# A change to a kernel

A Trainium2 kernel in raw Bass. Each change is traced through the code before it is run; then its result is given, and at the end why.

## The inputs

From the reference program:

~~~python
D_MODEL = 1024
BATCH = 1
SEQ = 512
DEPTH = 2
GRID_W = 64
CTX_LEN = 256
HEAD_DIM = 64
MIX_HALF = D_MODEL // 2
N_MOD = 9
D_FF = ((8 * D_MODEL // 3 + 127) // 128) * 128
EPS = 1e-6
ROPE_THETA = 10000.0
NEG = -1e30
N_EVEN = (DEPTH + 1) // 2
N_ODD = DEPTH // 2
A_HEADS = MIX_HALF // HEAD_DIM
A_KV_HEADS = A_HEADS // 4
WINDOW = 128
A_BLOCK = 128
A_W = A_HEADS * HEAD_DIM
A_KV = A_KV_HEADS * HEAD_DIM
B_GROUPS = MIX_HALF // HEAD_DIM
B_CHUNK = 128
B_W = B_GROUPS * HEAD_DIM
EVEN_SPLIT = [A_W, A_W + A_KV, A_W + 2 * A_KV, A_W + 2 * A_KV + B_W]
EVEN_IN = A_W + 2 * A_KV + 2 * B_W
EVEN_MIX = A_W + B_W
POOL_WINDOWS = (2, 4, 8, 16)
C_GROUPS = len(POOL_WINDOWS)
C_W = MIX_HALF
C_GROUP_W = C_W // C_GROUPS
D_HEADS = MIX_HALF // HEAD_DIM
D_W = D_HEADS * HEAD_DIM
NA_ROWS = 8
NA_COLS = 16
ODD_SPLIT = [C_W, C_W + D_W, C_W + 2 * D_W]
ODD_IN = C_W + 3 * D_W
ODD_MIX = C_W + D_W
DEPTH_2 = 1
HEAD_DIM_2 = 128
DN_HEADS = D_MODEL // 256
CONV_WIDTH = 4
CHUNK = 64
def setup_inputs(seed=0):
    out = dict(first_inputs(seed))
    for name, value in second_inputs(seed + 1).items():
        if name != "x":
            out[name + "_2"] = value
    return out
def setup_inputs(seed=0):
    import zlib
    import numpy as np
    out = dict(_drawn_inputs(seed))
    spreads = {}
    factors = {'ctx': 2.836,
     'a_q_gain': 8.0,
     'a_k_gain': 8.0,
     'a_sink': 8.0,
     'b_v_gain': 7.67,
     'b_bias': 3.44,
     'c_scale': 2.851,
     'd_q_gain': 8.0,
     'd_k_gain': 8.0,
     'd_rpb': 8.0,
     'norm_w_2': 5.685,
     'dn_dt_bias_2': 8.0,
     'dn_norm_w_2': 8.0,
     'q_norm_w_2': 8.0,
     'k_norm_w_2': 8.0}
    for name, (base, spread) in spreads.items():
        noise = np.random.default_rng([zlib.crc32(name.encode()), seed]).standard_normal(out[name].shape)
        drawn = base * np.exp(spread * noise) if base else spread * noise
        out[name] = jnp.asarray(drawn.astype(out[name].dtype))
    for name, factor in factors.items():
        out[name] = (out[name] * factor).astype(out[name].dtype)
    return out
~~~

## The kernel

This version passes the check below. Parts that the changes do not touch are left out, as marked.

~~~python
import concourse.bass as bass
from concourse import mybir
import numpy as np
from contextlib import ExitStack
P = 128
D = 1024
KD = D // P
TX, TC = 512, 256
T = TX + TC
DFF = 2816
NJ = DFF // P
JA = 11
# ... lines 13 to 17 left out
NBA = 8
class Steps:
    def __init__(self, sem, order):
        self.sem, self.order = sem, list(order)
    def at(self, tile, name):
        return tile // 2 * len(self.order) + self.order.index((tile % 2, name)) + 1
class Stage:
    def __init__(self, name, tiles, chunks, tokens, head=0, loop=True):
        self.name, self.tiles, self.chunks, self.tokens = name, tiles, chunks, tokens
        self.head = head
        self.loops = (tiles - 1 - head) // 4 if tiles >= 12 and loop else 0
# ... lines 29 to 46 left out
        s.first = n
        n += s.tiles
    return stages
def build(nc, t):
    f32, f32r = mybir.dt.float32, mybir.dt.float32r
    ALU, ACT, AX = mybir.AluOpType, mybir.ActivationFunctionType, mybir.AxisListType
    STAGES = plan()
    ST = {s.name: s for s in STAGES}
# ... lines 55 to 57 left out
    with ctx:
# ... lines 59 to 63 left out
        def sb(name, at, shape, dt=f32):
# ... lines 65 to 68 left out
        ZH_AT = region(words(KD, T))
        ZL_AT = region(words(KD, T))
# ... lines 71 to 75 left out
        SCR_AT = region(words(4, T))
        def small(name, shape, dt=f32):
            return sb(name, region(words(*shape)), shape, dt)
        h = sb("h", H_AT, [KD, T])
        zh = sb("zh", ZH_AT, [KD, T], f32r)
        zl = sb("zl", ZL_AT, [KD, T], f32r)
# ... lines 82 to 84 left out
        scr = sb("scr", SCR_AT, [4, T])
        ident = small("ident", [P])
        ones = small("ones", [P])
        sel64 = small("sel64", [38])
        sel128 = small("sel128", [38])
        perm_a = small("perm_a", [P])
        perm_b = small("perm_b", [P])
        mod = small("mod", [2, NMOD, KD, 2])
        amul = small("amul", [2, 3, KD, 2])
        ngain = small("ngain", [2, 3, KD])
        eps_c = small("eps_c", [4])
# ... lines 96 to 102 stand in the diff
        rinv = small("rinv", [4])
        dncol = small("dncol", [13, 16])
        psum = ctx.enter_context(nc.psum_tensor("psum", [P, 4096], f32))
        assert place["at"] <= nc.sbuf_usable_end, place["at"]
# ... lines 107 to 134 left out
        PADP = TX + 16
# ... lines 136 to 142 left out
        dz = sb("dz", d2, [4, TX])
# ... lines 144 to 155 left out
        wbah = sb("wbah", SCR_AT + words(9, P) + words(48 + 64), [KD, NBA], f32r)
        wbal = sb("wbal", SCR_AT + words(9, P) + words(48 + 128), [KD, NBA], f32r)
# ... lines 158 to 164 left out
        dsq = sb("dsq", d3, [2, TX])
        drr = sb("drr", d3 + words(2, TX), [2, TX])
# ... lines 167 to 170 left out
        sx = sb("sx", sw, [9, TX])
        s2 = sw + words(9, TX)
        svt = sb("svt", s2, [3, 4, P])
        sw_s = sb("sw_s", s2 + words(12, P), [2, 1280])
        sw_pt = sb("sw_pt", s2 + words(12, P) + words(2, 1280), [2, 1280])
# ... lines 176 to 186 left out
        def S(name):
            if name not in made:
                made[name] = ctx.enter_context(nc.semaphore(name))
            return made[name]
        raw_loaded = [S(f"raw_loaded{c}") for c in range(4)]
        w_hi, w_lo, tile_done, drained = S("w_hi"), S("w_lo"), S("tile_done"), S("drained")
# ... lines 193 to 202 left out
        def all_drained(stage):
            return stage.first + stage.tiles + 4
# ... lines 205 to 207 left out
        def segs(tokens):
            return [(0, TX)] if tokens == TX else [(0, TX), (TX, T)]
# ... lines 210 to 224 left out
        def run_tiles(eng, stage, one, done=0):
# ... lines 226 to 234 left out
        def split_hi(act, n, c, i):
# ... lines 236 to 245 left out
            nc.scalar.activation(wh[:, c % 2, 0:w], raw[:, c % 4, 0:w], ACT.Copy).then_inc(w_hi, 1)
        def split_lo(dve, n, c, i):
            if i is None and n >= NTILES:
                return
            w = STAGE_OF[c if i is not None else n].chunks * P
# ... lines 251 to 257 stand in the diff
                        last = nc.tensor.matmul(
                            psum[:, (c % 4) * 1024 + s:(c % 4) * 1024 + e],
                            w[:, c % 2, q * P:(q + 1) * P], x[:, q, s:e],
                            start=(q == 0 and j == 0), stop=(q == stage.chunks - 1 and j == 2))
                return last
            def weights(n):
                pe.wait_ge(w_lo, lo_ready(n))
                pe.wait_ge(drained, psum_free(n))
            def one(n, k, c, i):
                weights(n)
# ... lines 268 to 273 stand in the diff
                    weights(n)
                for q in range(stage.chunks):
                    chunk_ready(q)
                    for n in pair:
                        last = chunk(n, q)
                        if q == stage.chunks - 1:
                            last.then_inc(tile_done, 1)
            run_tiles(pe, stage, one, done=2 if chunk_ready else 0)
        def act_tiles(act, stage, use=None, early=False):
            def one(n, k, c, i):
                if not (early and i is None and k == 0):
                    split_hi(act, n + 1, c + 1, i)
                if use:
                    use(n, k, c, i)
            run_tiles(act, stage, one)
        def dve_tiles(dve, stage, use, early=False):
# ... lines 290 to 294 left out
        def drain_to(dve, stage, dst, lead=0, early=False, then=None):
            def use(n, k, c, i):
                dve.wait_ge(tile_done, sum_ready(n))
                o = dst[:, bass.ds(k, 1), lead:lead + stage.tokens] if i is not None else \
                    dst[:, k:k + 1, lead:lead + stage.tokens]
                a = psum[:, (c % 4) * 1024:(c % 4) * 1024 + stage.tokens].rearrange("p (a n) -> p a n", a=1)
                nc.vector.tensor_copy(o, a).then_inc(drained, 1)
                if then:
                    then(n, k)
            dve_tiles(dve, stage, use, early)
        def drain_residual(dve, stage, gate, norm=None):
            def use(n, k, c, i):
# ... lines 307 to 315 left out
                last.then_inc(drained, 1)
                if norm is not None and k >= 1:
                    add_squares(dve, norm, k - 1, stage.tokens)
            dve_tiles(dve, stage, use)
            if norm is not None:
# ... lines 321 to 328 stand in the diff
            nc.scalar.activation(scr[:, c % 2, 0:tokens], h[:, c, 0:tokens], ACT.Square).then_inc(n_sq, 1)
        def squares_of(act, k, stage):
            def use(n, c, _, i):
                act.wait_ge(drained, n + 5)
                square(act, k, c, stage.tokens)
            return use
        def add_squares(dve, k, c, tokens):
            dve.wait_ge(n_sq, KD * k + c + 1)
            s = scr[:, SQ_ALL, 0:tokens]
            if c == 0:
                nc.vector.tensor_copy(s, scr[:, 0, 0:tokens]).then_inc(n_add, 1)
            else:
                dve.wait_ge(n_add, KD * k + c)
# ... lines 342 to 354 stand in the diff
                for g, (s, e) in enumerate(segs(tokens)):
                    last = nc.scalar.activation(scr[:, c % 2, s:e], scr[:, c % 2, s:e], ACT.Identity,
                                                bias=bias(c, g), scale=scale(c, g))
                last.then_inc(n_zf, 1)
# ... lines 359 to 371 stand in the diff
                dve.wait_ge(n_hi, KD * k + c + 1)
                nc.vector.tensor_tensor(zl[:, c, 0:tokens], scr[:, c % 2, 0:tokens],
                                        zh[:, c, 0:tokens], ALU.subtract).then_inc(n_z, 1)
# ... lines 375 to 377 left out
        def after_norm(pe, k):
            return lambda q: pe.wait_ge(n_z, KD * k + q + 1)
# ... lines 380 to 400 left out
        def ffn_act(act, f):
# ... lines 402 to 405 left out
            for up, down, pairs in ffn_parts(f):
# ... lines 407 to 411 left out
                first = pairs == f * NJ
                act_tiles(act, up, silu, early=first)
                act_tiles(act, down, None if first else squares_of(act, k + 1, down))
        def ffn_dve(dve, f):
# ... lines 416 to 419 left out
            for up, down, pairs in ffn_parts(f):
                first = pairs == f * NJ
                def hidden(n, j, c, i):
# ... lines 423 to 435 left out
                    nc.vector.tensor_tensor(p, scr[:, b:b + 1, 0:tok],
                                            acc(c, tok).rearrange("p (a n) -> p a n", a=1),
                                            ALU.mult).then_inc(drained, 2)
                    dve.wait_ge(drained, n + 5)
# ... lines 440 to 450 left out
        def link(eng, name, ins):
            chain[name] = chain.get(name, 0) + 1
            ins.then_inc(S(name + "_chain"), 1)
            eng.wait_ge(S(name + "_chain"), chain[name])
# ... lines 455 to 466 left out
        def start_sp(sp):
            for dst, src in first_loads:
                sp.dma_start(dst[:], t[src]).then_inc(first_in, 16)
# ... lines 470 to 473 left out
        def start_pool(pool):
            for dst, src in const_loads:
                pool.dma_start(dst[:], t[src]).then_inc(consts, 16)
# ... lines 477 to 509 left out
        def start_act(act):
            act.wait_ge(first_in, 16 * len(first_loads))
            nc.scalar.activation(scc[:], csc[:], ACT.Silu).then_inc(silu_c, 1)
            for i in range(NADA):
# ... lines 514 to 516 left out
                nc.scalar.activation(adarow[0:2, i % 2, :], psum[0:2, i % 4 * 512:i % 4 * 512 + 512],
                                     ACT.Copy).then_inc(ada_row, 1)
# ... lines 519 to 522 left out
        def start_dve(dve):
# ... lines 524 to 539 left out
            for layer in range(2):
                for s in range(3):
                    nc.vector.scalar_tensor_tensor(amul[:, layer, s], mod[:, layer, 3 * s + 1], 1.0,
                                                   bc(ngain[:, layer, s, :], [P, KD, 2]), ALU.add, ALU.mult)
                    if s != 1:
                        nc.vector.tensor_scalar(mod[:, layer, 3 * s + 2], mod[:, layer, 3 * s + 2], 0.5,
                                                None, ALU.mult)
            link(dve, "dve", nc.vector.tensor_copy(nmx[:, 0:1], eps_c[:, 0:1]))
# ... lines 548 to 586 stand in the diff
            def rotate(it):
                if it.rope is None:
                    return
# ... lines 590 to 626 stand in the diff
            def rope(it):
                if it.rope is None:
                    return
# ... lines 630 to 654 stand in the diff
            if it.r + (it.rope is not None):
                eng.wait_ge(hn_f, it.r + (it.rope is not None))
        scr_sq, scr_rr = scr[:, 0:2, :], scr[:, 2:4, :]
        rope_a = (perm_a, ropea[:, 0, :], ropea[:, 1, :])
        group("even", [Item(ev[:, m, :], T, cols[:, (AQ if m < 4 else AK):(AQ if m < 4 else AK) + 1],
                            rope_a) for m in range(6)] +
              [Item(ev[:, 11 + m, :], T, cols[:, BV + m:BV + m + 1], None) for m in range(4)],
              64, 1.0 / 64, scr_sq, scr_rr)
        group("odd", [Item(okv[:, m, :], T, cols[:, DK:DK + 1], None) for m in range(4)] +
# ... lines 664 to 670 stand in the diff
        for hd in range(4):
# ... lines 672 to 678 stand in the diff
        class Unit:
            def __init__(self, keys, segs, vals, out, scale, s, pt, c0=0, sink=None, before=None):
                self.keys, self.segs, self.vals, self.out, self.scale = keys, segs, vals, out, scale
                self.s, self.pt, self.c0, self.sink, self.before = s, pt, c0, sink, before
        units = {}
        total = {"u": 0}
# ... lines 685 to 718 left out
        def att_act(act, name):
            us = units[name]
            for i in range(len(us) + 2):
                if 1 <= i <= len(us):
# ... lines 723 to 726 left out
                    nc.scalar.activation(u.pt[:, u.u % 2, 0:len(u.vals) * P],
                                         psum[:, PT0:PT0 + len(u.vals) * P], ACT.Copy).then_inc(at_pc, 1)
# ... lines 729 to 737 left out
                if i >= 2 and len(us[i - 2].out) == 3:
# ... lines 739 to 741 left out
                    nc.scalar.activation(u.out[1], psum[r, O0 + u.u % 2 * 512:O0 + u.u % 2 * 512 + P],
                                         ACT.Copy).then_inc(at_hi, 1)
# ... lines 744 to 798 left out
        def ev_units():
            us = []
            for hd in range(8):
# ... lines 802 to 808 left out
                for n in range(6):
                    s = slice(n * P, (n + 1) * P)
                    out = (r, zh[r, hd // 2, s], zl[r, hd // 2, s])
                    if n < 4:
# ... lines 813 to 820 left out
                        us.append(Unit(keys=keys, c0=c0, segs=[(c0, w, ev_mask[:, c0:c0 + w])],
                                            scale=0.125, vals=[val(x) for x in tiles], sink=sink,
                                            out=out, s=ev_s, pt=ev_pt))
                    else:
                        us.append(Unit(keys=[(q[:, s], k[:, TX:T], 0, 256)], segs=[(0, 256, None)],
                                            scale=0.125, vals=[val(4), val(5)], sink=sink, out=out,
# ... lines 827 to 917 left out
        def od_units():
            us = []
            for hd in range(8):
                r = slice(hd % 2 * 64, hd % 2 * 64 + 64)
                m = hd // 2
                for n in range(4):
# ... lines 924 to 930 left out
                    us.append(Unit(keys=[(q, okv[r, m, 0:TX], 0, TX), (q, okv[r, m, TX:T], TX, TC)],
                                        segs=[(0, TX, nbias[:, hd % 2, off:off + TX]), (TX, TC, None)],
                                        scale=0.125, before=before, s=od_s, pt=od_pt,
# ... lines 934 to 939 left out
        def odd_pool(pool):
            pool.wait_ge(n_z, KD * 5)
            pool.wait_ge(tile_done, sum_ready(OX.first - 1))
# ... lines 943 to 948 left out
        def odd_pe(pe):
# ... lines 950 to 952 left out
            pe.wait_ge(drained, all_drained(OKV))
# ... lines 954 to 972 left out
        def odd_act(act):
# ... lines 974 to 977 left out
            for g in range(4):
                act.wait_ge(pool_mm, g + 1)
                nc.scalar.activation(zh[:, g, 0:TX], psum[:, g * 512:g * 512 + TX], ACT.Copy,
                                     scale=cols[:, CS + g:CS + g + 1]).then_inc(pool_hi, 1)
# ... lines 982 to 985 left out
        def odd_dve(dve):
            split_lo(dve, OX.first + 1, OX.first + 1, None)
            norm_dve(dve, 4, T)
            drain_to(dve, OX, ox, early=True)
            dve.wait_ge(drained, all_drained(OX))
            for j in range(3):
                link(dve, "dve", nc.vector.memset(pa[:, j, :], 0.0))
            def pool_group(n, g):
# ... lines 994 to 999 left out
                src, n = 0, PADP
                for level in range(g + 1):
# ... lines 1002 to 1005 left out
                    src = dst
                mean = pa[:, src, 8 - w // 2:8 - w // 2 + TX]
                link(dve, "dve", nc.vector.tensor_tensor(mean, mean, pcnt[:, g, :], ALU.mult))
                nc.vector.tensor_tensor(ox[:, g, :], mean, ox[:, g, :], ALU.subtract).then_inc(pool_in, 1)
                dve.wait_ge(pool_in, g + 1)
            drain_to(dve, OKV, okv, then=pool_group)
# ... lines 1012 to 1015 left out
            def pool_out(g):
                dve.wait_ge(pool_hi, g + 1)
                nc.vector.scalar_tensor_tensor(zl[:, g, 0:TX], psum[:, g * 512:g * 512 + TX],
                                               cols[:, CS + g:CS + g + 1], zh[:, g, 0:TX],
                                               ALU.mult, ALU.subtract).then_inc(pool_lo, 1)
# ... lines 1021 to 1024 left out
            drain_residual(dve, OO, lambda c, g: mod[:, 1, 5, c, g:g + 1], 5)
        DI, DZ = ST["dn_in"], ST["dn_z"]
        dn_loaded, conv_d, conv_s, ba_mm, ba_w, z_silu, gates_d, dn_fin, dn_hi, dn_lo = [S(x) for x in
# ... lines 1028 to 1034 stand in the diff
        LV = range(1, 6)
        pe_n = ([(s, x) for s in (0, 1) for x in ("col", "row", "kk", "tm")] + [(0, "ut"), (1, "ut")] +
                [(s, f"{x}{lv}") for lv in LV for x in ("x", "tu") for s in (0, 1)] + [(0, "uw"), (1, "uw")] +
# ... lines 1038 to 1049 left out
        def bank(b, n=512):
# ... lines 1051 to 1059 left out
        def waiter(eng):
            return lambda steps, name, a: eng.wait_ge(steps.sem, steps.at(a, name))
# ... lines 1062 to 1209 left out
        def dn_pair_dve(dve, pair):
# ... lines 1211 to 1213 left out
            def done(ins, name, a):
                ins.then_inc(dd.sem, 1)
                dve.wait_ge(dd.sem, dd.at(a, name))
# ... lines 1217 to 1220 left out
            for a in pair:
# ... lines 1222 to 1238 left out
                tt(buf["qe"][:], dn[:, 0:4, tok], buf["wt"][:], ALU.mult).then_inc(dd.sem, 1)
# ... lines 1240 to 1247 left out
                tt(buf["ke"][:], bank4(5), bc(dncol[:, sm + 1, 4:8], full), ALU.mult).then_inc(dd.sem, 1)
                link(dve, "dve", tt(buf["uc"][:], buf["lt"][:], mid(dmask[:, 3, :], 4), ALU.mult))
                done(tt(buf["uu"][:], mid(ident[:, :], 4), buf["uc"][:], ALU.subtract), "u1", a)
                tt(buf["uc"][:], buf["lt"][:], mid(dmask[:, 4, :], 4), ALU.mult).then_inc(dd.sem, 1)
# ... lines 1252 to 1265 left out
            for a in pair:
                buf, sm = dnbs[a % 2], SM + 3 * (a % 2)
                for half in range(2):
# ... lines 1269 to 1273 left out
                    el = dncol[:, sm + 2, 0:8].rearrange("p (h s) -> p h s", h=4)[:, :, half]
                    link(dve, "dve", tt(buf["uc"][:], s0, bc(el, full), ALU.mult))
                    w(dp, f"up{half}", a)
# ... lines 1277 to 1292 stand in the diff
            pe.wait_ge(gates_d, 1)
            for pair in PAIRS:
                for a in pair:
# ... lines 1296 to 1298 left out
            pe.wait_ge(dd.sem, dd.at(3, "s1"))
            pe.wait_ge(da.sem, da.at(3, "o"))
            heads_pe(pe, "dn_o")
        def dn_act(act):
            split_hi(act, DI.first + 1, DI.first + 1, None)
            norm_act(act, 6, TX, lambda c, g: cols[:, NW2 + c:NW2 + c + 1], lambda c, g: eps_c[:, 2:3])
# ... lines 1305 to 1314 stand in the diff
            heads_act(act, "dn_qk")
            act.wait_ge(ba_mm, 1)
            ba = psum[:, BA0:BA0 + 4 * NBA].rearrange("p (a n) -> p a n", a=4)
# ... lines 1318 to 1322 left out
            nc.scalar.activation(dncol[:, SPE, :], dncol[:, SPE, :], ACT.Ln, bias=eps_c[:, 1:2]).then_inc(sp_s, 1)
            for pair in PAIRS:
                dn_pair_act(act, pair)
            act.wait_ge(da.sem, da.at(3, "o"))
            heads_act(act, "dn_o")
            act.wait_ge(dn_fin, 1)
            nc.scalar.activation(odnh[:], dz[:], ACT.Copy).then_inc(dn_hi, 1)
        sp_s, sp_d = S("softplus_act"), S("softplus_dve")
        def dn_dve(dve):
# ... lines 1332 to 1335 left out
            def conv(n, m):
                if m == 0:
                    dve.wait_ge(dn_loaded, 48)
                dve.wait_ge(drained, n + 5)
                if m >= 2:
                    dve.wait_ge(conv_s, m - 1)
                c = cacc[:, m % 2, :]
                link(dve, "dve", nc.vector.tensor_scalar(c, dn[:, m, 1:1 + TX], wconv[:, m, 0:1], None, ALU.mult))
                for j in range(1, 4):
                    ins = nc.vector.scalar_tensor_tensor(c, dn[:, m, 1 + j:1 + j + TX], wconv[:, m, j:j + 1], c,
                                                         ALU.mult, ALU.add)
                    if j < 3:
# ... lines 1348 to 1356 stand in the diff
            row = lambda r: dncol[:, r, :].rearrange("p (a n) -> p a n", a=4)
            dve.wait_ge(sp_s, 1)
            link(dve, "dve", nc.vector.tensor_tensor(row(SPX), ba[:, :, 4:8], mid(cols[:, DTB:DTB + 4], 4), ALU.add))
            link(dve, "dve", nc.vector.tensor_scalar(dncol[:, NAB, :], dncol[:, SPX, :], -1.0, None, ALU.mult))
# ... lines 1361 to 1371 left out
            dve.wait_ge(da.sem, da.at(3, "o"))
# ... lines 1373 to 1375 left out
            nc.vector.tensor_tensor(dz[:], dz[:], dn[:, 0:4, 4:DW], ALU.mult).then_inc(dn_fin, 1)
            dve.wait_ge(dn_hi, 1)
            nc.vector.tensor_tensor(odnl[:], dz[:], odnh[:], ALU.subtract).then_inc(dn_lo, 1)
            dve.wait_ge(dn_lo, 1)
        SW = [ST[f"swa{hd}_in"] for hd in range(4)]
        sw_loaded, svt_tr, svt_cp = S("sw_loaded"), S("swv_transposed"), S("swv_copied")
        def sw_units(hd):
            us = []
            for n in range(4):
# ... lines 1385 to 1388 left out
                for j, (g, a) in enumerate(blocks):
                    if j and j % 4 and blocks[j - 1][0] == g:
                        q, k, c, w = keys.pop()
                        first = blocks[j - w // P][1]
# ... lines 1393 to 1404 left out
        for hd in range(4):
# ... lines 1406 to 1408 left out
            pool.dma_start(smask[:], t["c_smask"]).then_inc(sw_loaded, 16)
            pool.dma_start(ropeb[:], t["c_ropeb"]).then_inc(sw_loaded, 16)
# ... lines 1411 to 1417 stand in the diff
                        pe.wait_ge(svt_cp, 3 * hd + g - 1)
                    for a in range(4):
                        last = nc.tensor.transpose(psum[:, 3072 + g % 2 * 512 + a * P:3072 + g % 2 * 512 + (a + 1) * P],
                                                   sx[:, 6 + g, a * P:(a + 1) * P], ident[:])
                    last.then_inc(svt_tr, 1)
                heads_pe(pe, f"swa{hd}")
                after_heads(pe, f"swa{hd}")
                pe.wait_ge(svt_cp, 3 * hd + 3)
                att_pe(pe, f"swa{hd}")
# ... lines 1427 to 1439 stand in the diff
                                          .rearrange("p (a n) -> p a n", a=4)).then_inc(svt_cp, 1)
                dve.wait_ge(sw_loaded, 32)
                heads_dve(dve, f"swa{hd}")
                att_dve(dve, f"swa{hd}", NU_ODD)
        SZ, GA, BD, BS, OU = ST["swa_z"], ST["gates"], ST["br_dn"], ST["br_swa"], ST["out"]
        sz_silu, sz_m, os_hi, os_lo, g_sig, mg_d, mg_hi, mg_lo, o_tr, o_cp, o_st = [S(x) for x in
# ... lines 1446 to 1448 left out
        def tail_pe(pe):
# ... lines 1450 to 1456 left out
            pe.wait_ge(drained, all_drained(OU))
# ... lines 1458 to 1464 left out
        def tail_act(act):
            act_tiles(act, SZ)
            act.wait_ge(drained, all_drained(SZ))
            nc.scalar.activation(szt[:], szt[:], ACT.Silu).then_inc(sz_silu, 1)
            act.wait_ge(sz_m, 1)
            nc.scalar.activation(osh[:], oswa[:], ACT.Copy).then_inc(os_hi, 1)
            act_tiles(act, GA)
            act.wait_ge(drained, all_drained(GA))
# ... lines 1473 to 1476 left out
            def upper(n, k, c, i):
                act.wait_ge(mg_d, k + 1)
                nc.scalar.activation(zh[:, k, 0:TX], gt[:, k, :], ACT.Copy).then_inc(mg_hi, 1)
            act_tiles(act, BS, upper)
            act_tiles(act, OU)
        def tail_dve(dve):
            drain_to(dve, SZ, szt)
            dve.wait_ge(sz_silu, 1)
            nc.vector.tensor_tensor(oswa[:], oswa[:], szt[:], ALU.mult).then_inc(sz_m, 1)
# ... lines 1486 to 1488 left out
            drain_to(dve, GA, gt)
            dve.wait_ge(g_sig, 4)
            def gate_dn(n, k, c, i):
                dve.wait_ge(tile_done, sum_ready(n))
                nc.vector.tensor_tensor(gt[:, k, :], acc(c, TX), gt[:, k, :], ALU.mult).then_inc(drained, 1)
            dve_tiles(dve, BD, gate_dn)
            def gate_swa(n, k, c, i):
                dve.wait_ge(tile_done, sum_ready(n))
                nc.vector.tensor_tensor(gt[:, 8 + k, :], acc(c, TX), gt[:, 8 + k, :], ALU.mult)\
                    .then_inc(drained, 1)
                dve.wait_ge(drained, n + 5)
# ... lines 1500 to 1522 left out
            load_tiles(sp, EI, t["ev_in"])
# ... lines 1524 to 1598 left out
        for first in heads:
# ... lines 1600 to 1662 left out
    a["ev_in"] = tiles(np.concatenate([w[:, :512], k0, k0, k1, k1, w[:, 640:]], 1), KD)
# ... lines 1664 to 1711 left out
~~~

## The check

Each version is built for the chip and then run in the instruction-level simulator with its race detector on. The run must end, and the outputs must be finite and agree with the reference within bounds. A version can fail by a data race, a semaphore race, a deadlock, NaN or inf, wrong values, a read of memory that it has not written, or a refusal by the build. The simulator fills memory that was never written with NaN and refuses most reads of bytes that still belong to an earlier tile.

## Change 1, to the kernel above

~~~diff
--- before.py
+++ after.py
@@ -96,7 +96,7 @@
         scc = small("scc", [KD, 2])
         csc = small("csc", [KD, 2])
         cols = small("cols", [64])
-        pickT = small("pickT", [2, P])
+        ncol = small("ncol", [T // P])
         nmx = small("nmx", [4])
         rsum = small("rsum", [4])
         esink = small("esink", [4])
@@ -251,7 +251,7 @@
             dve.wait_ge(w_hi, n + 1)
             nc.vector.tensor_tensor(wl[:, c % 2, 0:w], raw[:, c % 4, 0:w], wh[:, c % 2, 0:w],
                                     ALU.subtract).then_inc(w_lo, 1)
-        def products(pe, stage, xh, xl, chunk_ready=None):
+        def products(pe, stage, xh, xl, chunk_ready=None, then=None):
             def chunk(c, q):
                 for j, (w, x) in enumerate(((wh, xh), (wh, xl), (wl, xh))):
                     for s, e in segs(stage.tokens):
@@ -268,6 +268,8 @@
                 for q in range(stage.chunks):
                     last = chunk(c, q)
                 last.then_inc(tile_done, 1)
+                if then:
+                    then(k)
             if chunk_ready:
                 pair = (stage.first, stage.first + 1)
                 for n in pair:
@@ -321,8 +323,10 @@
                 add_squares(dve, norm, KD - 1, stage.tokens)
         n_sq, n_add, n_sum, n_sd, n_r, n_t, n_zf, n_hi, n_z = [S(x) for x in
             ("norm_sq", "norm_added", "norm_sum", "norm_sd", "norm_r", "norm_t", "norm_zf", "norm_hi", "norm_z")]
-        NPS = 3 * 1024
-        SQ_ALL, ROOT = 2, 3
+        n_spr = S("norm_spread")
+        SQ_ALL = 2
+        NPS = [(ST[name].first + 3) % 4 * 1024 for name in
+               ("ffn0_up_a", "ev_in", "ffn1_up_a", "ffn2_up_a", "od_in_x", "ffn3_up_a", "dn_in")]
         def square(act, k, c, tokens):
             if c >= 2:
                 act.wait_ge(n_add, KD * k + c - 1)
@@ -342,13 +346,18 @@
                 nc.vector.tensor_tensor(s, s, scr[:, c % 2, 0:tokens], ALU.add).then_inc(n_add, 1)
         def norm_pe(pe, k, tokens):
             pe.wait_ge(n_add, KD * (k + 1))
-            for s, e in segs(tokens):
-                last = nc.tensor.matmul(psum[:, NPS + s:NPS + e], ones[:], scr[:, SQ_ALL, s:e],
-                                        start=True, stop=True)
+            for a in range(tokens // P):
+                last = nc.tensor.matmul(psum[:, NPS[k] + a:NPS[k] + a + 1], scr[:, SQ_ALL, a * P:(a + 1) * P],
+                                        ones[:, 0:1], start=True, stop=True)
             last.then_inc(n_sum, 1)
+            pe.wait_ge(n_r, k + 1)
+            for a in range(tokens // P):
+                last = nc.tensor.matmul(psum[:, NPS[k] + a * P:NPS[k] + (a + 1) * P],
+                                        ncol[:, a:a + 1].to_broadcast([P, P]), ident[:], start=True, stop=True)
+            last.then_inc(n_spr, 1)
         def norm_act(act, k, tokens, scale, bias):
             act.wait_ge(n_sum, k + 1)
-            nc.scalar.activation(scr[:, ROOT, 0:tokens], psum[:, NPS:NPS + tokens], ACT.Sqrt,
+            nc.scalar.activation(ncol[:, 0:tokens // P], psum[:, NPS[k]:NPS[k] + tokens // P], ACT.Sqrt,
                                  bias=eps_c[:, 0:1], scale=1.0 / D).then_inc(n_sd, 1)
             for c in range(KD):
                 act.wait_ge(n_t, KD * k + c + 1)
@@ -359,13 +368,13 @@
                 act.wait_ge(n_zf, KD * k + c + 1)
                 nc.scalar.activation(zh[:, c, 0:tokens], scr[:, c % 2, 0:tokens], ACT.Copy).then_inc(n_hi, 1)
         def norm_dve(dve, k, tokens):
-            root = scr[:, ROOT, 0:tokens]
+            factors = psum[:, NPS[k]:NPS[k] + tokens]
             dve.wait_ge(n_sd, k + 1)
-            nc.vector.reciprocal(root, root).then_inc(n_r, 1)
-            dve.wait_ge(n_r, k + 1)
+            nc.vector.reciprocal(ncol[:, 0:tokens // P], ncol[:, 0:tokens // P]).then_inc(n_r, 1)
+            dve.wait_ge(n_spr, k + 1)
             def scaled(c):
                 nc.vector.tensor_tensor(scr[:, c % 2, 0:tokens], h[:, c, 0:tokens],
-                                        root, ALU.mult).then_inc(n_t, 1)
+                                        factors, ALU.mult).then_inc(n_t, 1)
             scaled(0)
             scaled(1)
             for c in range(KD):
@@ -548,39 +557,60 @@
             nc.vector.tensor_copy(nmx[:, 0:1], eps_c[:, 0:1]).then_inc(mod_done, 1)
         hn_sq, hn_mm, hn_sd, hn_r, hn_bc, hn_n, hn_rot, hn_tmp, hn_f = [S("head_" + x) for x in
             ("sq", "sum", "root", "r", "spread", "normed", "rotated", "rot_parts", "roped")]
-        NR = 20
         class Item:
             def __init__(self, src, tokens, gain, rope):
                 self.src, self.tokens, self.gain, self.rope = src, tokens, gain, rope
         class Group:
-            def __init__(self, number, items, width, mean, sq, rr):
+            def __init__(self, number, items, width, mean, sq, rr, early):
                 self.number, self.items, self.width, self.mean, self.sq, self.rr = number, items, width, mean, sq, rr
-                self.tokens = max(it.tokens for it in items)
-            def pick(self, i):
-                return sel64[:, 18 - 2 * i:38 - 2 * i] if self.width == 64 else sel128[:, 18 - i:38 - i]
-            def spread(self, i):
-                if self.width == 64:
-                    return pickT[0:NR, self.items[i].k % 2, :]
-                return ident[0:NR, i:i + 1].to_broadcast([NR, P])
+                self.early = early
+                self.sums, self.spreads, self.rots = (512, (1536, 3584), (2560, 512)) if early else \
+                    (0, (1024, 3072), (2048, 2560))
+                self.heads = P // width
+                at = 0
+                for it in items:
+                    it.at = at
+                    at += it.tokens // P * self.heads
+                self.total = at
+            def pick(self):
+                return sel64[:, 18:20] if self.width == 64 else sel128[:, 18:19]
+            def factors(self, it, a):
+                if self.heads == 2:
+                    return self.sq[:, it.k % 2, a * P:(a + 1) * P]
+                return self.rr[:, 0, it.at + a:it.at + a + 1].to_broadcast([P, P])
         groups, counts = {}, {"k": 0, "r": 0}
-        hn_pick = S("head_picker")
-        def make_picker(gr, i):
-            if gr.width == 64 and i < len(gr.items):
-                nc.vector.tensor_copy(pickT[0:NR, gr.items[i].k % 2, :].rearrange("p (a n) -> p a n", a=2),
-                                      ident[0:NR, 2 * i:2 * i + 2].unsqueeze(2).to_broadcast([NR, 2, 64]))\
-                    .then_inc(hn_pick, 1)
-        def group(name, items, width, mean, sq, rr):
+        hn_rep = S("head_repeated")
+        def group(name, items, width, mean, sq, rr, early=0):
             for it in items:
                 it.k, it.r = counts["k"], counts["r"]
                 counts["k"] += 1
                 counts["r"] += it.rope is not None
-            groups[name] = Group(len(groups), items, width, mean, sq, rr)
-        HROT = 2048
-        def spread_at(it):
-            c = 3072 if it.k % 2 else 1024
+            groups[name] = Group(len(groups), items, width, mean, sq, rr, early)
+        def spread_at(gr, it):
+            c = gr.spreads[it.k % 2]
             return psum[:, c:c + it.tokens]
-        def rot_at(it):
-            return psum[:, HROT + it.r % 2 * 512:HROT + it.r % 2 * 512 + TX]
+        def rot_at(gr, it):
+            return psum[:, gr.rots[it.r % 2]:gr.rots[it.r % 2] + TX]
+        def head_sums(pe, gr, i):
+            it = gr.items[i]
+            pe.wait_ge(hn_sq, it.k + 1)
+            for a in range(it.tokens // P):
+                c = gr.sums + it.at + a * gr.heads
+                last = nc.tensor.matmul(psum[:, c:c + gr.heads], gr.sq[:, it.k % 2, a * P:(a + 1) * P], gr.pick(),
+                                        start=True, stop=True)
+            last.then_inc(hn_mm, 1)
+        def head_spread(pe, gr, i):
+            it = gr.items[i]
+            if gr.heads == 2:
+                pe.wait_ge(hn_rep, it.k + 1)
+            else:
+                pe.wait_ge(hn_r, gr.number + 1)
+            if i >= 2:
+                pe.wait_ge(hn_n, it.k - 1)
+            for a in range(it.tokens // P):
+                last = nc.tensor.matmul(spread_at(gr, it)[:, a * P:(a + 1) * P], gr.factors(it, a), ident[:],
+                                        start=True, stop=True)
+            last.then_inc(hn_bc, 1)
         def heads_pe(pe, name):
             gr = groups[name]
             items = gr.items
@@ -590,37 +620,49 @@
                 pe.wait_ge(hn_n, it.k + 1)
                 if it.r >= 2:
                     pe.wait_ge(hn_tmp, it.r - 1)
-                nc.tensor.matmul(rot_at(it), it.rope[0][:], it.src[:, 0:TX], start=True, stop=True)\
+                nc.tensor.matmul(rot_at(gr, it), it.rope[0][:], it.src[:, 0:TX], start=True, stop=True)\
                     .then_inc(hn_rot, 1)
+            if not gr.early:
+                for i in range(len(items)):
+                    head_sums(pe, gr, i)
             for i, it in enumerate(items):
-                pe.wait_ge(hn_sq, it.k + 1)
-                for s, e in segs(it.tokens):
-                    ends = [x for x in items if x.tokens >= e][-1]
-                    last = nc.tensor.matmul(psum[0:NR, s:e], gr.pick(i), gr.sq[:, it.k % 2, s:e],
-                                            start=i == 0, stop=it is ends)
-                last.then_inc(hn_mm, 1)
-            pe.wait_ge(hn_r, gr.number + 1)
-            for i, it in enumerate(items):
-                if i >= 2:
-                    pe.wait_ge(hn_n, it.k - 1)
-                if gr.width == 64:
-                    pe.wait_ge(hn_pick, it.k + 1)
-                for s, e in segs(it.tokens):
-                    last = nc.tensor.matmul(spread_at(it)[:, s:e], gr.spread(i), gr.rr[0:NR, 0, s:e],
-                                            start=True, stop=True)
-                last.then_inc(hn_bc, 1)
+                if i >= gr.early:
+                    head_spread(pe, gr, i)
                 if i >= 1:
                     rotate(items[i - 1])
             rotate(items[-1])
+        def head_square(act, gr, i):
+            it = gr.items[i]
+            if i >= 2:
+                act.wait_ge(hn_mm, it.k - 1)
+            nc.scalar.activation(gr.sq[:, it.k % 2, 0:it.tokens], it.src, ACT.Square).then_inc(hn_sq, 1)
+        def head_roots(act, gr):
+            act.wait_ge(hn_mm, gr.items[-1].k + 1)
+            nc.scalar.activation(gr.rr[:, 0, 0:gr.total], psum[:, gr.sums:gr.sums + gr.total], ACT.Sqrt,
+                                 bias=eps_c[:, 0:1], scale=gr.mean).then_inc(hn_sd, 1)
         def heads_act(act, name):
             gr = groups[name]
-            for i, it in enumerate(gr.items):
-                if i >= 2:
-                    act.wait_ge(hn_mm, it.k - 1)
-                nc.scalar.activation(gr.sq[:, it.k % 2, 0:it.tokens], it.src, ACT.Square).then_inc(hn_sq, 1)
-            act.wait_ge(hn_mm, gr.items[-1].k + 1)
-            nc.scalar.activation(gr.rr[0:NR, 0, 0:gr.tokens], psum[0:NR, 0:gr.tokens], ACT.Sqrt,
-                                 bias=eps_c[0:NR, 0:1], scale=gr.mean).then_inc(hn_sd, 1)
+            if not gr.early:
+                for i in range(len(gr.items)):
+                    head_square(act, gr, i)
+                head_roots(act, gr)
+            if gr.heads == 2:
+                act.wait_ge(hn_r, gr.number + 1)
+                for i, it in enumerate(gr.items):
+                    if i >= 2:
+                        act.wait_ge(hn_bc, it.k - 1)
+                    n = it.tokens // P * 2
+                    nc.scalar.activation(gr.sq[:, it.k % 2, 0:it.tokens].rearrange("p (n d) -> p n d", n=n),
+                                         gr.rr[:, 0, it.at:it.at + n].unsqueeze(2).to_broadcast([P, n, 64]),
+                                         ACT.Copy).then_inc(hn_rep, 1)
+        def head_reciprocals(dve, gr):
+            dve.wait_ge(hn_sd, gr.number + 1)
+            nc.vector.reciprocal(gr.rr[:, 0, 0:gr.total], gr.rr[:, 0, 0:gr.total]).then_inc(hn_r, 1)
+        def head_norm(dve, gr, i):
+            it = gr.items[i]
+            dve.wait_ge(hn_bc, it.k + 1)
+            nc.vector.scalar_tensor_tensor(it.src, it.src, it.gain, spread_at(gr, it), ALU.mult, ALU.mult)\
+                .then_inc(hn_n, 1)
         def heads_dve(dve, name):
             gr = groups[name]
             items = gr.items
@@ -630,25 +672,23 @@
                 _, cos, sin = it.rope
                 x, part = it.src[:, 0:TX], gr.rr[:, 1, 0:TX]
                 dve.wait_ge(hn_rot, it.r + 1)
-                nc.vector.tensor_tensor(part, rot_at(it), sin, ALU.mult).then_inc(hn_tmp, 1)
+                if it.r:
+                    dve.wait_ge(hn_f, it.r)
+                nc.vector.tensor_tensor(part, rot_at(gr, it), sin, ALU.mult).then_inc(hn_tmp, 1)
                 link(dve, "dve", nc.vector.tensor_tensor(x, x, cos, ALU.mult))
                 dve.wait_ge(hn_tmp, it.r + 1)
                 nc.vector.tensor_tensor(x, x, part, ALU.add).then_inc(hn_f, 1)
-                dve.wait_ge(hn_f, it.r + 1)
-            rr = gr.rr[0:NR, 0, 0:gr.tokens]
-            make_picker(gr, 0)
-            make_picker(gr, 1)
-            dve.wait_ge(hn_sd, gr.number + 1)
-            nc.vector.reciprocal(rr, rr).then_inc(hn_r, 1)
+            if not gr.early:
+                head_reciprocals(dve, gr)
             for i, it in enumerate(items):
-                dve.wait_ge(hn_bc, it.k + 1)
-                nc.vector.scalar_tensor_tensor(it.src, it.src, it.gain, spread_at(it), ALU.mult, ALU.mult)\
-                    .then_inc(hn_n, 1)
-                make_picker(gr, i + 2)
+                if i >= gr.early:
+                    head_norm(dve, gr, i)
                 if i >= 1:
                     rope(items[i - 1])
             dve.wait_ge(hn_n, items[-1].k + 1)
             rope(items[-1])
+            if items[-1].rope:
+                dve.wait_ge(hn_f, items[-1].r + 1)
         def after_heads(eng, name):
             it = groups[name].items[-1]
             eng.wait_ge(hn_n, it.k + 1)
@@ -664,7 +704,7 @@
               [Item(ox[:, 4 + m, :], TX, cols[:, DQ:DQ + 1], None) for m in range(4)],
               64, 1.0 / 64, scr_sq, scr_rr)
         group("dn_qk", [Item(dn[:, m, 4:DW], TX, (float(P) ** -0.5 if m < 4 else 1.0), None)
-                        for m in range(8)], 128, 1.0, dsq, drr)
+                        for m in range(8)], 128, 1.0, dsq, drr, early=6)
         group("dn_o", [Item(dn[:, m, 4:DW], TX, cols[:, DNW:DNW + 1], None) for m in range(4)],
               128, 1.0 / P, dsq, drr)
         rope_b = (perm_b, ropeb[:, 0, :], ropeb[:, 1, :])
@@ -672,7 +712,7 @@
             group(f"swa{hd}", [Item(sx[:, m, :], TX,
                                     cols[:, (QN if m < 3 else KN) + m % 3:(QN if m < 3 else KN) + m % 3 + 1],
                                     rope_b) for m in range(6)],
-                  128, 1.0 / P, sw_s[:, :, 0:TX], sw_pt[:, :, 0:TX])
+                  128, 1.0 / P, sw_s[:, :, 0:TX], sw_pt[:, :, 0:TX], early=2)
         at_qk, at_s, at_e, at_p, at_t, at_pc, at_pv, at_hi, at_o = [S("att_" + x) for x in
             ("scores", "scores_read", "exp", "probs", "transposed", "probs_t", "pv", "out_hi", "out")]
         PT0, O0 = 1536, 3072
@@ -1028,7 +1068,8 @@
             ("dn_loaded", "conv_done", "conv_silu", "ba_sum", "ba_split", "z_silu", "decay_done",
              "dn_gated", "dn_hi", "dn_lo")]
         s_zero = S("state_zero")
-        BA0 = 1536
+        BA0, BAR = 2048, 2560
+        ba_rows, ba_cp = S("ba_rows"), S("ba_rows_copied")
         ALOG, DTB = 35, 39
         BETA, SPX, SPM, SPE, GG, EAL, NAB = 0, 1, 2, 3, 4, 5, 6
         SM = 7
@@ -1277,16 +1318,25 @@
                     done(tt(s1, buf["uc"][:], bank4(1 + 3 * half), ALU.add), f"s{half}", a)
         def dn_pe(pe):
             norm_pe(pe, 6, TX)
-            products(pe, DI, zh, zl, after_norm(pe, 6))
-            products(pe, DZ, zh, zl)
+            qk = groups["dn_qk"]
+            products(pe, DI, zh, zl, after_norm(pe, 6),
+                     then=lambda k: head_sums(pe, qk, k - 3) if 3 <= k < 11 else None)
+            def spread_two(k):
+                if k >= 1:
+                    head_spread(pe, qk, 2 * k - 2)
+                    head_spread(pe, qk, 2 * k - 1)
+            products(pe, DZ, zh, zl, then=spread_two)
+            pe.wait_ge(ba_w, 2)
+            for c in range(KD):
+                for j, (x, w) in enumerate(((zh, wbah), (zh, wbal), (zl, wbah))):
+                    last = nc.tensor.matmul(psum[0:NBA, BAR:BAR + TX], w[:, c, :], x[:, c, 0:TX],
+                                            start=(c == 0 and j == 0), stop=(c == KD - 1 and j == 2))
+            last.then_inc(ba_rows, 1)
             pe.wait_ge(drained, all_drained(DZ))
-            pe.wait_ge(ba_w, 2)
+            pe.wait_ge(ba_cp, 1)
             for a in range(4):
-                s = slice(a * P, (a + 1) * P)
-                for c in range(KD):
-                    for j, (x, w) in enumerate(((zh, wbah), (zh, wbal), (zl, wbah))):
-                        last = nc.tensor.matmul(psum[:, BA0 + a * NBA:BA0 + (a + 1) * NBA], x[:, c, s], w[:, c, :],
-                                                start=(c == 0 and j == 0), stop=(c == KD - 1 and j == 2))
+                last = nc.tensor.transpose(psum[:, BA0 + a * NBA:BA0 + (a + 1) * NBA],
+                                           drr[0:NBA, 1, a * P:(a + 1) * P], ident[0:NBA, 0:NBA])
             last.then_inc(ba_mm, 1)
             heads_pe(pe, "dn_qk")
             after_heads(pe, "dn_qk")
@@ -1305,10 +1355,23 @@
             def conv_silu(m):
                 act.wait_ge(conv_d, m + 1)
                 nc.scalar.activation(dn[:, m, 4:DW], cacc[:, m % 2, :], ACT.Silu).then_inc(conv_s, 1)
-            act_tiles(act, DI, lambda n, k, c, i: conv_silu(k - 1) if k else None, early=True)
+            qk = groups["dn_qk"]
+            def chunk_done(n, k, c, i):
+                if k:
+                    conv_silu(k - 1)
+                if 1 <= k <= 8:
+                    act.wait_ge(conv_s, k)
+                    head_square(act, qk, k - 1)
+            act_tiles(act, DI, chunk_done, early=True)
             act.wait_ge(dn_loaded, 48)
             nc.scalar.activation(wbah[:], wba[:], ACT.Copy).then_inc(ba_w, 1)
-            act_tiles(act, DZ, lambda n, k, c, i: conv_silu(11) if k == 0 else None)
+            def last_chunk(n, k, c, i):
+                if k == 0:
+                    conv_silu(11)
+                    head_roots(act, qk)
+            act_tiles(act, DZ, last_chunk)
+            act.wait_ge(ba_rows, 1)
+            nc.scalar.activation(drr[0:NBA, 1, :], psum[0:NBA, BAR:BAR + TX], ACT.Copy).then_inc(ba_cp, 1)
             act.wait_ge(drained, all_drained(DZ))
             nc.scalar.activation(dz[:], dz[:], ACT.Silu).then_inc(z_silu, 1)
             act.wait_ge(conv_s, 12)
@@ -1348,9 +1411,16 @@
                         link(dve, "dve", ins)
                 ins.then_inc(conv_d, 1)
             drain_to(dve, DI, dn, lead=4, early=True, then=conv)
-            drain_to(dve, DZ, dz)
             dve.wait_ge(ba_w, 1)
             nc.vector.tensor_tensor(wbal[:], wba[:], wbah[:], ALU.subtract).then_inc(ba_w, 1)
+            qk = groups["dn_qk"]
+            def norm_two(n, k):
+                if k == 0:
+                    head_reciprocals(dve, qk)
+                else:
+                    head_norm(dve, qk, 2 * k - 2)
+                    head_norm(dve, qk, 2 * k - 1)
+            drain_to(dve, DZ, dz, then=norm_two)
             heads_dve(dve, "dn_qk")
             dve.wait_ge(ba_mm, 1)
             ba = psum[:, BA0:BA0 + 4 * NBA].rearrange("p (a n) -> p a n", a=4)
@@ -1411,7 +1481,14 @@
         def swa_pe(pe):
             pe.wait_ge(dn_lo, 1)
             for hd in range(4):
-                products(pe, SW[hd], zh, zl)
+                gr = groups[f"swa{hd}"]
+                def along(k):
+                    if 1 <= k <= 6:
+                        head_sums(pe, gr, k - 1)
+                    if k == 7:
+                        head_spread(pe, gr, 0)
+                        head_spread(pe, gr, 1)
+                products(pe, SW[hd], zh, zl, then=along)
                 pe.wait_ge(drained, all_drained(SW[hd]))
                 for g in range(3):
                     if g >= 2:
@@ -1427,13 +1504,26 @@
                 pe.wait_ge(at_o, NU_ODD + 4 * (hd + 1))
         def swa_act(act):
             for hd in range(4):
-                act_tiles(act, SW[hd])
-                act.wait_ge(drained, all_drained(SW[hd]))
+                gr = groups[f"swa{hd}"]
+                def squares(n, k, c, i):
+                    if k < 6:
+                        act.wait_ge(drained, n + 5)
+                        head_square(act, gr, k)
+                    if k == 6:
+                        head_roots(act, gr)
+                act_tiles(act, SW[hd], squares)
                 heads_act(act, f"swa{hd}")
                 att_act(act, f"swa{hd}")
         def swa_dve(dve):
             for hd in range(4):
-                drain_to(dve, SW[hd], sx)
+                gr = groups[f"swa{hd}"]
+                def along(n, k):
+                    if k == 6:
+                        head_reciprocals(dve, gr)
+                    if k == 7:
+                        head_norm(dve, gr, 0)
+                        head_norm(dve, gr, 1)
+                drain_to(dve, SW[hd], sx, then=along)
                 for g in range(3):
                     dve.wait_ge(svt_tr, 3 * hd + g + 1)
                     nc.vector.tensor_copy(svt[:, g], psum[:, 3072 + g % 2 * 512:3584 + g % 2 * 512]
~~~

### Trace

1. The hunks, in order.
- `pickT` goes, `ncol` [T // P] comes (SBUF shrinks).
- `products` gains `then(k)`, called after each tile that goes through `one`.
- Norm: `ROOT` goes; `NPS` becomes a per-norm slot; `n_spr` is new.
- `norm_pe`, `norm_act`, `norm_dve`: the sums become token columns, the root sits in `ncol`, and the spread factors are read from PSUM.
- Heads: the picker goes and `hn_rep` comes. Early groups use PSUM `sums` 512, `spreads` (1536, 3584), `rots` (2560, 512); other groups use 0, (1024, 3072), (2048, 2560).
- `rope`: the `hn_f` wait moves ahead of the write to `part`.
- `dn_qk` gets early=6, each `swa{hd}` early=2.
- `BA0` moves to 2048, `BAR` 2560 is new, with `ba_rows` and `ba_cp`.
- `dn_pe`, `dn_act`, `dn_dve`: head work is interleaved with DI and DZ, and the `wbal` split comes before DZ.
- `swa_pe`, `swa_act`, `swa_dve`: head work is interleaved with SW[hd].

2. Norm sums. For a = 0..5, `scr[:, SQ_ALL, a*P:(a+1)*P]` against `ones[:, 0:1]` gives column NPS[k]+a with one token per partition. ACT takes the root into `ncol` after `n_sum`, DVE inverts after `n_sd`, and PE waits `n_r`. The spread has out[m, n] = ncol[n, a], which is token n's factor on every partition. It overwrites the sum columns only after ACT has read them, because `n_r` follows `n_sd`. With 768 tokens, chunks 0..3 fill one bank and 4..5 the next, so none straddles.

3. Does a weight tile overwrite the factors? `NPS` is the slot of tile first+3. The pair first, first+1 uses two other slots and cannot finish before `n_z` reaches KD*k+8, which follows every `scaled`. Tile first+3 comes later on PE. For the norms after the first, earlier use of that slot is tile first-1, drained before the last of the squares that feed `n_add`. This closes on `chunk_ready(q)`. The DVE operands are one PSUM and one SBUF input, which the Trainium skill's PSUM page allows (at most one tensor input from PSUM).

4. Group "even": ten items, 6 blocks, 2 heads: 120 columns in bank 0. Item m starts at 12m. The ACT repeat makes 64-wide runs in the order a*2+head, and the matmul against `ident` turns run (a, head) into partitions head*64.. for token block a. `sq` is reused from item 2 on after `hn_bc >= it.k - 1`, the spread of item k-2. `sel64[:, 18:20]` is the old pick(0)'s first two columns. Values agree.

5. `rope`: `part` of item r is written after `hn_f >= r`, the previous add. `x` was written by `head_norm`, and `hn_rot` follows `hn_n`, so the read is ordered. The last roped item is waited at the end. Nothing is lost there.

6. DI interleaving. PE calls `then` at k=2..11 because `done=2`; sums 0..7 happen at k=3..10, all eight. ACT at k=1 makes conv_silu(0) and square 0; at k=3 square 2 waits for sums 0, issued by PE after tile 3, whose weights ACT split at k=2. At k=8 square 7 waits for sums 5, issued after tile 8, split at k=7. No cycle appears. DZ k=0 takes the roots, DVE inverts, PE spreads 0,1 after tile 1, 2,3 after tile 2, 4,5 after tile 3; each waits for the norm two items back, done one trip earlier. Items 6,7 are left to `heads_pe`, matching early=6.

7. PSUM there: DI and DZ tiles are 512 wide in banks 0, 2, 4, 6; sums sit in bank 1, spreads in 3 and 7, `BAR` in 5. `BA0` is bank 4, written after `all_drained(DZ)` and `ba_cp`. The matmul [P, 8] by [P, 512] fills partitions 0..7; ACT copies them to `drr[0:NBA, 1]`, and the transposes return 128 by 8 per block. `ba_w >= 2` needs both splits, and DVE now makes its split before the DZ drain, so no wait is starved. The overlay that places `d3` is left out and is not judged.

8. swa interleaving, hd=0. Earlier items are 10 + 8 + 8 + 4 = 30, so item 0 has k=30 and its spread goes to 1536; item 1 (k=31) goes to 3584; item 2 to 1536; item 3 (k=33) to 3584. ACT squares item k after `drained >= n + 5`; sums 0..5 follow tiles 1..6; roots come at k=6; reciprocals at k=6 on DVE; spreads 0,1 after tile 7; norms 0,1 on DVE at k=7. The waits progress.

9. What else uses bank 7 here? The V transposes: `psum[:, 3072 + g % 2 * 512 + ...]`, so g=1 writes 3584..4095. They follow `drained, all_drained(SW[hd])`, whose last drain (tile 8) stands after norm 1 on DVE, so spread 1 has been read. That direction is ordered.

10. The other direction: can a later spread overwrite the g=1 transpose before DVE copies it to `svt`? PE's only copy wait ahead of `heads_pe` is `pe.wait_ge(svt_cp, 3 * hd + g - 1)` at g=2, for hd=0 the value 1, which is the g=0 copy. The wait for 3 * hd + 3 comes after `after_heads`. Inside `heads_pe`:
- i=0: nothing, early.
- i=1: `rotate(items[0])` needs `hn_n >= 31` (met at k=7) and, with r=6, `hn_tmp >= 5`, met in "even". Writes 2560.
- i=2: spread 2 needs `hn_n >= 31`, met; writes 1536. Then rotate(1), r=7, needs `hn_n >= 32` and `hn_tmp >= 6`, both met; writes 512.
- i=3: spread 3 needs `hn_r` of the group (met at k=6) and `hn_n >= 32`, norm 1, met at k=7. Writes 3584..4095.

None of these values depends on the g=1 copy.

11. DVE side: after `drain_to` it waits `svt_tr >= 2` and reads `psum[:, 3584:4096]` into `svt[:, 1]`, incrementing `svt_cp` to 2. No PE instruction up to spread 3 waits for 2. Before the change the first spread waited for `hn_r`, which DVE issued in `heads_dve` after all three copies, and that covered it; moving the reciprocals and norms 0, 1 ahead of the copies removed that order. So a PE write and a DVE read of the same bytes and the same bank are unordered. The Trainium skill's PSUM page calls two engines in one bank and quadrant at once a collision, not arbitrated by hardware.

12. For hd=1 the waits are `hn_tmp >= 11` and 12, met by the previous head, so the same hole recurs. The 512 rotation bank is safe: the roots were read before `hn_r`.

13. Weighing: the norm, dn and even/odd paths close on the printed lines. The fault met first is the unordered pair on bank 7 in swa hd=0: spread 3 against the svt copy of g=1. Copy timing might let values survive, but the race detector looks for a missing order, and none exists. Forecast: a data race.

Verdict before the run: it fails with a data race (chance of passing: 5 in 100).

### Result

The version failed with a data race.

~~~text
PsumBankConflict: PSUM bank conflict (core 0): PE WRITE(psum) and the earlier DVE READ(psum) both use PSUM bank 7, partitions 0-31, and nothing orders them: the earlier instruction is DVE instruction #1853 and engine PE is only synchronized with DVE instructions through #1852.
Prior Instruction I-7567 : DVE TensorCopy wait:S[swv_transposed]>=2 out=[dt.float32@svt_131_set+512:[[1536, 128], [1, 512]]] in=[dt.float32@psum_set+3584:[[4096, 128], [1, 512]]]  update:S[swv_copied]++1
Current Instruction I-20751 :  PE Matmult wait:S[head_normed]>=32 out=[dt.float32@psum_set+3584:[[4096, 128], [1, 128]]] in=[dt.float32@ident_56_set:[[128, 128], [1, 128]], dt.float32@sw_pt_133_set+12:[[2560, 128], [0, 128]]] start_tensor_calc=True stop_tensor_calc=True tile_size=(128, 128) tile_position=(0, 0) 
~~~

## Trying a fix

Steps 10 and 11 found this. I-7567 is the DVE copy of g=1 (`swv_transposed` >= 2, `psum` +3584); I-20751 is PE's spread 3 (`head_normed` >= 32), whose `sw_pt` offset 12 is item 3's `at`. PE needs `svt_cp` before `heads_pe`.

~~~diff
--- before.py
+++ after.py
@@ -1498,7 +1498,7 @@
                                                    sx[:, 6 + g, a * P:(a + 1) * P], ident[:])
                     last.then_inc(svt_tr, 1)
+                pe.wait_ge(svt_cp, 3 * hd + 3)
                 heads_pe(pe, f"swa{hd}")
                 after_heads(pe, f"swa{hd}")
-                pe.wait_ge(svt_cp, 3 * hd + 3)
                 att_pe(pe, f"swa{hd}")
                 pe.wait_ge(at_o, NU_ODD + 4 * (hd + 1))
~~~

All three copies now precede every spread and rotation of `heads_pe`, in each of the four heads. No cycle arises: DVE issues the copies before `heads_dve`, and they need only `svt_tr`, which PE raises before the moved wait. `att_pe` still follows it. No count or space changes. What remains is a second race that this one hid, in later heads or in left-out attention lines; the printed `at_o` wait speaks against it. Chance of passing: 86 in 100.

The patched version passed the check.

The run confirms the order of spread 3 after the g=1 copy, in the simulator only, as the patched version was not run on a chip. The patch cures the fault but adds more order than needed: the value `3 * hd + 2`, placed before spread 3, would do, with the wait for `3 * hd + 3` left in its old place ahead of `att_pe`. The moved wait also holds spread 2 and the first two rotations behind all three copies, and so gives up that overlap with them. Nothing in the change is undone.

## Why change 1 failed

The rule is that accesses by two different engines to one PSUM bank and 32-partition quadrant need a wait that orders them, and that a write must come after every read that still needs the old bytes. The Trainium skill's PSUM page says to guard by bank and quadrant.

Two things protected these lines before the change. Odd spreads of these 512-token items went to 3072, bank 6, so the spreads of the swa heads left bank 7 alone. The first spread also waited for `hn_r`, issued after all three copies.

A run on a chip can go wrong too (not run): that page says such a meeting is not arbitrated and raises an error, and here the bytes also coincide.

The trace in hindsight. Steps 10 and 11 decided it. Step 5 is false: "The last roped item is waited at the end" fails for "even", whose `items[-1].rope` is None, so `heads_dve` skips that wait; the printed guard is `after_heads`, with `hn_f >= 6`, for an engine that calls it. Step 11 is incomplete: it names the lost `hn_r` order but not the move of the odd spreads into bank 7. In step 6, "each waits for the norm two items back" is false for spreads 0 and 1, since `head_spread` has that wait only for `i >= 2`; the absence of a cycle stands. Step 6 also takes the effect of `done=2` from `run_tiles`, which is left out, and step 7 leaves the `d3` overlay open; the pass of the patched version shows no fault from either in the simulator. Step 12's recurrence at hd=1 was not run in isolation; the moved wait stands inside the loop over `hd` and covers it.

To carry over. When an access moves to a new PSUM bank, or work moves ahead of a copy, list what the other engines do in that bank and quadrant and find the wait that orders each pair.
